# A change to a kernel

A Trainium2 kernel in Tile. Each change is traced through the code before it is run; then its result is given, and at the end why.

## The inputs

From the reference program:

~~~python
D_MODEL = 1024
BATCH = 1
SEQ = 512
DEPTH = 1
N_GROUPS = 4
GROUP_WIDTH = D_MODEL // N_GROUPS
HEAD_DIM = 64
GROUP_HEADS = GROUP_WIDTH // HEAD_DIM
CONV_CH = GROUP_WIDTH
CONV_WIDTH = 3
NSA_HEADS = GROUP_HEADS
CMP_LEN = 32
CMP_STRIDE = 16
SLC_LEN = 64
N_SLC = 16
WINDOW = 512
CMP_HIDDEN = GROUP_WIDTH
MLA_HEADS = GROUP_HEADS
Q_LORA = 3 * GROUP_WIDTH // 4
KV_LORA = GROUP_WIDTH // 2
NOPE_DIM = HEAD_DIM
ROPE_DIM = HEAD_DIM // 2
V_DIM = HEAD_DIM
ROPE_THETA = 10000.0
SB_HEADS = GROUP_HEADS
N_BUCKETS = 32
MAX_DISTANCE = 128
D_FF = 4 * D_MODEL
Q_BLOCK = 128
EPS = 1e-6
A_SIZES = [CONV_CH] * 3
NSA_SIZES = [NSA_HEADS * HEAD_DIM] + [HEAD_DIM] * 6 + [3 * NSA_HEADS]
MLA_SIZES = [Q_LORA, KV_LORA, ROPE_DIM]
SB_SIZES = [SB_HEADS * HEAD_DIM] * 3
IN_SIZES = A_SIZES + NSA_SIZES + MLA_SIZES + SB_SIZES
IN_COLS = sum(IN_SIZES)
f32 = jnp.float32
MEM_LEN = 256
HG_HEADS = 4
HG_KEY_DIM = 128
HG_VAL_DIM = 128
HG_KW = HG_HEADS * HG_KEY_DIM
HG_CHUNK = 64
def setup_inputs(seed=0):
    out = dict(first_inputs(seed))
    for name, value in second_inputs(seed + 1).items():
        if name != "x":
            out[name + "_2"] = value
    return out
def setup_inputs(seed=0):
    import zlib
    import numpy as np
    out = dict(_drawn_inputs(seed))
    spreads = {}
    factors = {'conv_b': 6.658,
     'nsa_q_norm': 8.0,
     'nsa_k_norm': 8.0,
     'mla_q_a_norm': 7.111,
     'mla_kv_norm': 5.164,
     'mla_q_norm': 7.855,
     'mla_k_norm': 7.165,
     'out_norm_w': 3.592,
     'norm2_w': 3.543,
     'norm_mix_2': 8.0,
     'lower_bounds_2': 8.0,
     'hg_norm_2': 8.0,
     'attn_sink_2': 8.0,
     'norm_mem_2': 8.0,
     'norm_mem_kv_2': 8.0,
     'norm_ffn_2': 20.468,
     'conv_b_2': 56.433,
     'final_norm_2': 8.039}
    for name, (base, spread) in spreads.items():
        noise = np.random.default_rng([zlib.crc32(name.encode()), seed]).standard_normal(out[name].shape)
        drawn = base * np.exp(spread * noise) if base else spread * noise
        out[name] = __import__('jax').numpy.asarray(drawn.astype(out[name].dtype))
    for name, factor in factors.items():
        out[name] = (out[name] * factor).astype(out[name].dtype)
    return out
~~~

## The kernel

This version passes the check below. Parts that the changes do not touch are left out, as marked.

~~~python
import math
from contextlib import ExitStack
import numpy as np
import concourse.bacc as bacc
import concourse.bass as bass
import concourse.tile as tile
from concourse import mybir
from concourse.bass_utils import run_bass_kernel_spmd
F32 = mybir.dt.float32
F32R = mybir.dt.float32r
U8 = mybir.dt.uint8
I32 = mybir.dt.int32
AF = mybir.ActivationFunctionType
OP = mybir.AluOpType
AX = mybir.AxisListType
PSUM = bass.MemoryType.PSUM
DRAM = bass.MemoryType.DRAM
P = 128
S = 512
D = 1024
NT = S // P
# ... lines 22 to 30 left out
def shape_constants():
    c = {}
    ident = np.eye(P, dtype=np.float32)
# ... lines 34 to 118 left out
class HL:
    def __init__(self, hi, lo):
        self.hi, self.lo = hi, lo
    def __getitem__(self, ix):
        return HL(self.hi[ix], self.lo[ix])
class Kern:
# ... lines 125 to 135 left out
    def T(self, pool, shape, dt, tag, bufs=None):
        self.n += 1
        if "mem" in self.dbgd or self.memlog is not None:
            sz = 4
            for d in shape[1:]:
                sz *= d
            self.memlog.setdefault(id(pool), {})[tag] = (sz, bufs)
        kw = {} if bufs is None else {"bufs": bufs}
        return pool.tile(list(shape), dt, name=f"{tag}_{self.n}", tag=tag, **kw)
# ... lines 145 to 147 left out
    def vec(self, name, p=P):
        o, n = VEC[name]
        return self.vecs[:p, o:o + n]
    def mm3(self, out, a, b, start=True, stop=True, skip=False):
        mm = self.nc.tensor.matmul
        mm(out, a.hi, b.hi, start=start, stop=False, skip_group_check=skip)
        mm(out, a.hi, b.lo, start=False, stop=False, skip_group_check=skip)
        mm(out, a.lo, b.hi, start=False, stop=stop, skip_group_check=skip)
    def split(self, hl, src, scale=None, lo_eng=None, hi_eng=None):
        nc = self.nc
        if scale is None:
            nc.scalar.activation(hl.hi, src, AF.Copy)
            (lo_eng or nc.vector).tensor_sub(hl.lo, src, hl.hi.bitcast(F32))
        else:
            nc.scalar.activation(hl.hi, src, AF.Copy, scale=scale)
            nc.vector.scalar_tensor_tensor(hl.lo, src, scale, hl.hi.bitcast(F32),
                                           op0=OP.mult, op1=OP.subtract)
    def hl(self, pool, shape, tag, bufs=None):
        return HL(self.T(pool, shape, F32R, tag + "h", bufs), self.T(pool, shape, F32R, tag + "l", bufs))
# ... lines 167 to 192 left out
    def wunit(self, w, r0, nk, segs):
# ... lines 194 to 199 left out
        raw, hi, lo = (self.T(self.wp, [P, 1024], dt, tg, bufs)[:, :nk * n].rearrange("p (k c) -> p k c", c=n)
# ... lines 201 to 223 left out
    def ps(self, tag):
        if tag == "mm":
            return self.T(self.mmp, [P, 512], F32, tag, 4)
        if tag not in self.tags:
            tag = self.spare
        return self.T(self.axp, [P, 512], F32, tag, self.tags[tag])
    def tproj_g(self, H, w, segs, evac, N=S, row_order=None, r0=0, nxt=None):
        KT = len(H)
# ... lines 232 to 236 left out
        for ui, u in enumerate(units):
            nk = min(2, KT - u)
# ... lines 239 to 251 left out
    def nproj_g(self, H, w, segs, evac, ntok=NT, nxt=None):
        KT = len(H)
# ... lines 254 to 257 left out
        for ui, u in enumerate(units):
            nk = min(2, KT - u)
# ... lines 260 to 326 left out
        self.split(nm.H[k], x, scale=nm.w[:, k:k + 1])
# ... lines 328 to 387 left out
    def setup(self):
        nc, tc, ctx, A = self.nc, self.tc, self.ctx, self.A
        self.cp = cp = ctx.enter_context(tc.tile_pool(name="cp", bufs=1))
        self.xp = ctx.enter_context(tc.tile_pool(name="xp", bufs=1))
        self.sp = ctx.enter_context(tc.tile_pool(name="sp", bufs=2))
        self.wp = ctx.enter_context(tc.tile_pool(name="wp", bufs=3))
        self.hp = ctx.enter_context(tc.tile_pool(name="hp", bufs=1))
# ... lines 395 to 400 left out
        self.ident = cm[:, 0:P]
# ... lines 402 to 460 left out
    def mixers1(self):
        nc, tc, A = self.nc, self.tc, self.A
        w = A["w_in"][0]
        self.phase(L=2, pT=1, o=1)
        with tc.tile_pool(name="xin", bufs=1) as xin:
# ... lines 466 to 478 left out
        with tc.tile_pool(name="mx", bufs=1) as mp:
            self.mp = mp
            self.yT = [None] * 8
            sqk = [None] * 4
# ... lines 483 to 488 left out
            qN = self.T(mp, [P, NT, 256], F32, "qN")
            svN = self.T(mp, [P, NT, 256], F32, "svN")
            def ev_qv(t, b):
                nc.scalar.activation(qN[:, t, :], b[:, :256], AF.Copy, scale=nm.rs[:, t:t + 1])
                nc.vector.tensor_scalar(svN[:, t, :], b[:, 256:512], nm.rs[:, t:t + 1], None, op0=OP.mult)
# ... lines 494 to 497 left out
            def side():
# ... lines 499 to 510 left out
                def ev_kv(t, b):
                    nc.scalar.activation(kvN[:, t, :], b, AF.Copy, scale=nm.rs[:, t:t + 1])
                yield from self.nproj_g(nm.H, w, [(1152, 268)], ev_kv, nxt=(w, 0, 2, [(1420, 352)]))
                self.nsa_norms(mp, qN, kvN)
            def side2():
                def ev_ncv(t, b):
                    nc.scalar.activation(ncv[:, t, :], b, AF.Copy, scale=nm.rs[:, t:t + 1])
# ... lines 518 to 522 left out
                self.group_out(ySB, 3, "pT")
# ... lines 524 to 529 left out
                for h in range(4):
                    hd.append(self.mla_head(h, st["mla"]))
# ... lines 532 to 535 left out
                for k in (6, 7, 0):
                    self.yH[k] = HL(self.T(mp, [P, S], F32R, "mla_p", 3), self.T(mp, [P, S], F32R, "mla_t", 3))
                self.yH[1] = self.hl(mp, [P, S], "cB", 1)
                for k in (6, 7, 0, 1):
                    self.operand(k, slice(0, S))
                yield from self.residual_g(self.yH, A["w_out"][0], row_order=[3, 0], nxt=(A["w_out"][0], 256, 2, [(0, 512)]))
            hd = []
            self.fq.append(side())
            heads = [self.sb_head(mp, h, sqk, svN, ySB) for h in range(4)]
# ... lines 545 to 564 left out
            n = self.nsa_prep(mp, qN, st["kvN"])
# ... lines 566 to 575 left out
            self.operand(2, slice(0, S))
            self.operand(3, slice(0, S))
            self.drain()
            self.group_out(yM, 2, "pT", direct=True)
# ... lines 580 to 582 left out
    def rotary_tables(self):
# ... lines 584 to 594 left out
        nc.vector.tensor_scalar(ni, ang, 1.0 / (2.0 * math.pi), None, op0=OP.mult)
# ... lines 596 to 598 left out
        for c in (c1, c2, c3):
            nc.vector.scalar_tensor_tensor(ang, nf, -c, ang, op0=OP.mult, op1=OP.add)
        for sgn in (1.0, -1.0):
            nc.vector.tensor_scalar(nf, ang, sgn, math.pi, op0=OP.mult, op1=OP.is_gt)
            nc.vector.scalar_tensor_tensor(ang, nf, -sgn * 2.0 * math.pi, ang, op0=OP.mult, op1=OP.add)
# ... lines 604 to 608 left out
        nc.vector.tensor_scalar(self.rS[:, :, 0:8], self.rS[:, :, 8:16], -1.0, None, op0=OP.mult)
        nc.vector.scalar_tensor_tensor(nf, ang, -1.0, ang, op0=OP.mult, op1=OP.max)
        nc.vector.tensor_scalar(nf, nf, -1.0, 0.5 * math.pi, op0=OP.mult, op1=OP.add)
        keep(nc.scalar.activation(self.rC[:, :, 8:16], nf, AF.Sin))
        nc.vector.tensor_copy(self.rC[:, :, 0:8], self.rC[:, :, 8:16])
    def group_stats(self, pool, yN, g, n=NT):
# ... lines 615 to 620 left out
        for t in range(n):
            nc.vector.tensor_scalar(yN[:, t, :], yN[:, t, :], rs[:, t:t + 1], None, op0=OP.mult)
    def group_out(self, yN, g, tag, direct=False, t0=0, t1=NT):
        nc = self.nc
        cols = slice(t0 * P, t1 * P)
        for c in range(2):
            b = self.ps(tag)
            for t in range(t1 - t0):
                nc.tensor.transpose(b[:, t * P:(t + 1) * P], yN[:, t, c * P:(c + 1) * P], self.ident)
# ... lines 630 to 632 left out
            else:
                if self.yT[k] is None:
                    self.yT[k] = self.T(self.mp, [P, S], F32, f"yT{k}")
                nc.scalar.activation(self.yT[k][:, cols], b[:, :(t1 - t0) * P], AF.Copy)
    def operand(self, k, cols, src=None):
        if self.yH[k] is None:
            self.yH[k] = self.hl(self.hp, [P, S], f"H{ {2: 6, 3: 7}.get(k, k)}", 1)
        self.split(self.yH[k][:, cols], self.yT[k][:, cols] if src is None else src,
                   scale=self.vec("on")[:, k:k + 1])
    def junk(self, pool):
        return self.T(pool, [P, 256], F32, "junk", 1)
    def attend(self, pool, logits, nk, v, o, s, tags=("sba", "sbe", "pT"), bound=None, done=None):
        nc = self.nc
        st = {}
        def first():
            L = logits()
            nm = self.T(pool, [P, 1], F32, tags[0] + "m", 6)
            nc.vector.tensor_reduce(nm, L[:, :nk], axis=AX.X, op=OP.max, negate=True)
# ... lines 651 to 653 left out
            nc.scalar.activation(p[:, :nk], L[:, :nk], AF.Exp, bias=nm, accum_out=s())
        def second():
            b = self.ps(tags[2])
            for t in range(nk // P):
                nc.tensor.transpose(b[:, t * P:(t + 1) * P], st["p"][:, t * P:(t + 1) * P], self.ident)
            pT = st["pT"] = self.T(pool, [P, 512], F32, tags[1], 3)
            self.evn += 1
            if self.evn % 2:
                nc.scalar.activation(pT[:, :nk], b[:, :nk], AF.Copy)
            else:
                nc.vector.tensor_copy(pT[:, :nk], b[:, :nk])
        def third():
            nt = nk // P
            for t in range(nt):
                nc.tensor.matmul(o(), st["pT"][:, t * P:(t + 1) * P], v(t), start=(t == 0), stop=(t == nt - 1))
            if done is not None:
                done()
        return first, second, third
    def trans_hl(self, pool, tiles, rows, scale, tag, bufs=1, ps="tr"):
        nc = self.nc
        b = self.ps(ps)
        for t, a in enumerate(tiles):
            nc.tensor.transpose(b[:rows, t * P:(t + 1) * P], a, self.ident)
        n = len(tiles) * P
# ... lines 678 to 683 stand in the diff
        hs = slice((h % 2) * 64, (h % 2) * 64 + 64)
        q, k = sqk[h // 2], sqk[2 + h // 2]
        bank = {0: 0, 1: 1, 2: 2, 3: 1}
        widths = [512, 512, 256]
        def R(kt, t, q0=None):
            o = 384 if kt == 3 else 0
            q0 = kt if q0 is None else q0
            return t[bank[kt]][:, o + (q0 - kt) * P: o + (NT - kt) * P]
# ... lines 692 to 695 left out
        def first():
            st["z"] = z = [self.ps('L'), self.ps('L'), self.ps('pT')]
            for kt in (0, 1, 3, 2):
                self.mm3(R(kt, z), k[hs, kt * P:(kt + 1) * P], q[hs, kt * P:S], start=(kt != 3), stop=True, skip=True)
            st["hi"], st["lo"] = [], []
            for i in range(3):
# ... lines 702 to 704 left out
                nc.scalar.activation(e, e, AF.Exp, scale=-1.0)
# ... lines 706 to 708 left out
                hl = self.hl(mp, [P, 512], "sbL", 3)
                self.split(hl[:, :n], e)
                st["hi"].append(hl.hi)
                st["lo"].append(hl.lo)
        def second():
            z = st["z"]
            for kt in range(NT):
                for m, j in [(self.trir, kt)] + [(self.negr, j) for j in range(kt + 1, NT)]:
                    for src in (st["hi"], st["lo"]):
                        nc.tensor.matmul(R(kt, z, j), m, R(j, src), start=False, stop=True, skip_group_check=True)
            st["a"] = []
            for i in range(3):
# ... lines 721 to 723 left out
                st["a"].append(a)
        def third():
# ... lines 726 to 730 left out
            nc.scalar.activation(ySB[:, :, h * 64:(h + 1) * 64], ov, AF.Copy)
        return first, second, third
    def conv(self, mp, nm, w):
        nc = self.nc
        v = [None] * 2
        def ev_cu(c, b):
# ... lines 737 to 744 left out
            cw = self.vec(f"cw{c}")
            y = self.yT[c] = self.T(self.mp, [P, S], F32, f"yT{c}", 1)
            nc.vector.tensor_scalar(y, v[c], cw[:, 2:3], self.vec("cb")[:, c:c + 1], op0=OP.mult, op1=OP.add)
            for sh in (1, 2):
                nc.vector.scalar_tensor_tensor(y[:, sh:], v[c][:, :S - sh], cw[:, 2 - sh:3 - sh], y[:, sh:],
                                               op0=OP.mult, op1=OP.add)
# ... lines 751 to 775 left out
    def nsa_norms(self, mp, qN, kvN):
        nc = self.nc
        ss = self.T(mp, [P, NT, 6], F32, "nss", 1)
        for t in (0, 2):
            sq = self.T(mp, [P, 2, 256], F32, "ev", 2)
            nc.scalar.activation(sq, qN[:, t:t + 2], AF.Square)
            nc.vector.tensor_reduce(ss[:, t:t + 2, 0:4], sq.rearrange("p t (h d) -> p t h d", d=64), axis=AX.X, op=OP.add)
        kview = kvN[:, :, 0:256].rearrange("p t (b c) -> p t b c", b=2)[:, :, :, 0:64]
        sqk = self.T(mp, [P, NT, 2, 64], F32, "ev", 2)
        nc.scalar.activation(sqk, kview, AF.Square)
        nc.vector.tensor_reduce(ss[:, :, 4:6], sqk, axis=AX.X, op=OP.add)
        rr = self.T(mp, [P, NT, 6], F32, "nrr", 1)
        self.rsqrt_mean(mp, rr, ss, 1.0 / 64, "nrr")
        for t in range(NT):
            qv = qN[:, t, :].rearrange("p (h d) -> p h d", d=64)
            nc.vector.tensor_mul(qv, qv, rr[:, t, 0:4].unsqueeze(2).to_broadcast([P, 4, 64]))
        for br in range(2):
            kb = kview[:, :, br, :]
            nc.vector.tensor_mul(kb, kb, rr[:, :, 4 + br:5 + br].to_broadcast([P, NT, 64]))
    def nsa_prep(self, mp, qN, kvN):
# ... lines 796 to 801 left out
        b = self.ps('pT')
# ... lines 803 to 810 left out
        TB = []
        for hp in range(2):
            Tf = self.T(mp, [P, 2, 256], F32, "sba", 3)
            nc.sync.dma_start(Tf, bass.AP(scr.tensor, scr.offset + hp * 2 * OHN + 1, [[1, P], [OHN, 2], [1, 256]]))
            tb = self.hl(mp, [P, 2, 256], "sbL", 3)
            self.split(tb, bass.AP(Tf.tensor, Tf.offset + 255, [Tf.ap[0], [256, 2], [-1, 256]]))
# ... lines 817 to 820 left out
                nc.gpsimd.tensor_copy(Tc[:, i, 2 * hp:2 * hp + 2, n0:n1 + 1],
                                      bass.AP(Tf.tensor, Tf.offset + 16 * (14 - s0),
                                              [Tf.ap[0], [256, 2], [-16, n1 - n0 + 1]]))
                if n0 > 0:
                    nc.gpsimd.memset(Tc[:, i, 2 * hp:2 * hp + 2, :n0], 0.0)
        kview = kvN[:, :, 0:256].rearrange("p t (b c) -> p t b c", b=2)[:, :, :, 0:64]
        wq = self.T(mp, [P, 1], F32, "wq8", 1)
        nc.vector.tensor_scalar(wq, self.vec("nsaq"), 0.125, None, op0=OP.mult)
# ... lines 829 to 835 stand in the diff
            nc.gpsimd.tensor_copy(kd[:, :, 0, :], kview[:, :, br, :])
            nc.gpsimd.tensor_copy(kd[:, :, 1, :], kview[:, :, br, :])
            self.fill(3)
            kT.append(self.trans_hl(mp, [kd[:, t].rearrange("p a d -> p (a d)") for t in range(NT)], P,
                                    self.vec(f"nsak{br + 1}"), f"sqk{2 + br}", ps="pT"))
        g = self.T(mp, [P, NT, 12], F32, "ng", 1)
        nc.scalar.activation(g, kvN[:, :, 256:268], AF.Exp, scale=-1.0)
        nc.vector.tensor_scalar(g, g, 1.0, None, op0=OP.add)
        nc.vector.reciprocal(g, g)
        gv = g.rearrange("p t (h b) -> p t b h", b=3)
        return qT, kT, gv, TB, Tc
    def nsa_units(self, mp, qts, kvN, prep, out):
        nc = self.nc
        qT, kT, gv, TB, Tc, kcT, vbd = prep
        units = []
        def nop():
            pass
        def tile_units(qt):
            qs = slice(qt * P, (qt + 1) * P)
            nk = (qt + 1) * P
# ... lines 856 to 863 stand in the diff
                nc.vector.tensor_reduce(mc, lc, axis=AX.X, op=OP.max)
                nc.vector.tensor_scalar(mc, mc, -1.0e20, None, op0=OP.max)
                nc.vector.tensor_sub(lc, lc, mc.unsqueeze(2).to_broadcast([P, 4, 32]))
                nc.scalar.activation(lc, lc, AF.Exp)
                sc = self.T(mp, [P, 4], F32, "nsc", 2)
                nc.vector.tensor_reduce(sc, lc, axis=AX.X, op=OP.add)
                nc.vector.tensor_scalar(sc, sc, 1.0e-30, None, op0=OP.max)
                nc.vector.reciprocal(sc, sc)
                nc.vector.tensor_mul(sc, sc, gv[:, qt, 0, :])
                nc.vector.tensor_mul(lc, lc, sc.unsqueeze(2).to_broadcast([P, 4, 32]))
            def c_second():
                b = self.ps('pT')
                nc.tensor.transpose(b[:, :P], st["lc"].rearrange("p h n -> p (h n)"), self.ident)
                pc = st["pc"] = self.T(mp, [P, P], F32, "npc", 1)
                nc.scalar.activation(pc, b[:, :P], AF.Copy)
            def c_third():
                oc = self.ps('pT')
                nc.tensor.matmul(oc[:, :256], st["pc"], vbd, start=True, stop=True)
                st["y"] = self.T(mp, [P, 1, 256], F32, "yq", 2)
                nc.scalar.activation(st["y"][:, 0, :], oc[:, :256], AF.Copy)
            def o(br, h):
                if "ov" not in st:
                    st["ov"] = self.ps('o').rearrange("p (b h d) -> p b h d", b=2, h=4)
                return st["ov"][:, br, h, :]
            def s(br, h):
                if "s" not in st:
# ... lines 890 to 898 stand in the diff
                    Lb, tb = L[:, nk - 256:nk], TB[h]
                nc.tensor.matmul(Lb, self.identr, tb.hi, start=False, stop=True, skip_group_check=True)
                nc.tensor.matmul(Lb, self.identr, tb.lo, start=False, stop=True, skip_group_check=True)
                return L
            def done():
                cf = self.T(mp, [P, 2, 4], F32, "ncf", 2)
                nc.vector.reciprocal(cf, st["s"])
                nc.vector.tensor_mul(cf, cf, gv[:, qt, 1:3, :])
# ... lines 907 to 909 left out
                for br in range(2):
                    nc.gpsimd.tensor_add(y, y, ob[:, br].rearrange("p h d -> p (h d)"))
                self.group_stats(mp, st["y"], 1, 1)
            group = (lambda: None, lambda: self.group_out(st["y"], 1, "pT", t0=qt, t1=qt + 1),
                     lambda: None)
            units.append((c_first, nop, nop))
            first = len(units)
            for br in range(2):
                for h in range(4):
                    vo = 64 + br * 128
                    units.append(self.attend(mp, lambda br=br, h=h: logits(br, h), nk,
                                             lambda t, vo=vo: kvN[:, t, vo:vo + 64], lambda br=br, h=h: o(br, h),
                                             lambda br=br, h=h: s(br, h), done=done if (br, h) == (1, 3) else None))
            units.insert(first + 4, (nop, c_second, c_third))
            return group
        for i, qt in enumerate(qts):
# ... lines 926 to 932 left out
    def compress_hidden(self, mp, AK, AV, out, nxt):
        nc, A = self.nc, self.A
        hid = self.ps('mm')
        for t, (src, off) in enumerate(((AK, 0), (AV, 1))):
            blk = self.T(mp, [P, 16, 32], F32, "ev", 2)
            nc.gpsimd.memset(blk[:, :, 31:32], 0.0)
            for half in range(2):
                v = src[:, 16 * half:16 * half + 496].rearrange("p (n l) -> p l n", l=16)
                v = v.rearrange("p (l two) n -> p l two n", two=2)[:, :, off, :]
                ps = self.vec(f"pos{t}")[:, 8 * half:8 * half + 8]
                nc.vector.tensor_add(blk[:, 8 * half:8 * half + 8, 0:31], v, ps.unsqueeze(2).to_broadcast([P, 8, 31]))
            B = self.hl(mp, [P, 16, 32], "cB", 1)
            self.split(B, blk)
            for u in range(4):
# ... lines 947 to 949 left out
                for k in range(4):
                    l = 4 * u + k
                    self.mm3(hid[:32, t * 256:(t + 1) * 256], B[:, l, :], W[:, k, :], start=(l == 0), stop=(l == 15))
# ... lines 953 to 955 left out
        nc.scalar.activation(e, hid[:32, :], AF.Copy)
        out["hid"] = e
    def compress_out(self, mp, out):
        nc, A = self.nc, self.A
        e = out["hid"]
        b = self.ps('L')
        for j in range(4):
            nc.tensor.transpose(b[:, j * 32:(j + 1) * 32], e[:, j * P:(j + 1) * P], self.ident[:32, :32])
        z = b[:, :P].rearrange("p (j n) -> p j n", n=32)
        hT = self.T(mp, [P, 4, 32], F32, "chT", 1)
        nc.scalar.activation(hT, z, AF.Exp, scale=-1.0)
# ... lines 967 to 972 left out
        kv = self.ps('L')
# ... lines 974 to 979 left out
        ss = self.T(mp, [32, 1], F32, "css", 1)
        nc.scalar.activation(sq, kv[:32, :64], AF.Square, accum_out=ss)
        rs = self.T(mp, [32, 1], F32, "crs", 1)
        self.rsqrt_mean(mp, rs, ss, 1.0 / 64, "crs")
        for a in range(2):
            nc.vector.tensor_scalar(kn[:, a * 64:(a + 1) * 64], kv[:32, :64], rs, None, op0=OP.mult)
        yield
        vn = self.T(mp, [32, 64], F32, "cvn", 1)
# ... lines 988 to 999 stand in the diff
            nc.sync.dma_start(vbd[h * 32:h * 32 + 31, h * 64:(h + 1) * 64], vn[:31, :])
        out["comp"] = kcT, vbd
        yield
    def mla_stats(self, mp, ncv):
        nc = self.nc
        ss = self.T(mp, [P, NT, 2], F32, "mss", 1)
        for t in range(NT):
            nc.scalar.activation(self.junk(mp)[:, :192], ncv[:, t, :192], AF.Square, accum_out=ss[:, t, 0:1])
            nc.scalar.activation(self.junk(mp)[:, :128], ncv[:, t, 192:320], AF.Square, accum_out=ss[:, t, 1:2])
        nc.vector.tensor_scalar(ss[:, :, 0:1], ss[:, :, 0:1], 128.0 / 192.0, None, op0=OP.mult)
        rr = self.T(mp, [P, NT, 2], F32, "mrr", 1)
        self.rsqrt_mean(mp, rr, ss, 1.0 / 128, "mrr")
        for t in range(NT):
            nc.vector.tensor_scalar(ncv[:, t, 0:192], ncv[:, t, 0:192], rr[:, t, 0:1], None, op0=OP.mult)
            nc.vector.tensor_scalar(ncv[:, t, 192:320], ncv[:, t, 192:320], rr[:, t, 1:2], None, op0=OP.mult)
    def mla_trans(self, mp, ncv):
        nc = self.nc
        r = []
        for c0, n, wn in ((0, P, "qa0"), (P, 64, "qa1"), (192, P, "kva")):
            b = self.ps("mm")
            for t in range(NT):
                nc.tensor.transpose(b[:n, t * P:(t + 1) * P], ncv[:, t, c0:c0 + n], self.ident)
            hl = HL(self.T(mp, [P, S], F32R, "mla_p", 3), self.T(mp, [P, S], F32R, "mla_t", 3))
            self.split(hl[:n], b[:n, :], scale=self.vec(wn, n))
            r.append(hl[:n])
        return r
    def mla_proj(self, mp, ncv, cq, out):
        nc, A = self.nc, self.A
        qN = [self.T(self.xp, [P, 4, 96], F32, f"x{t}") for t in range(NT)]
        kN = [self.T(self.xp, [P, 4, 96], F32, f"x{NT + t}") for t in range(NT)]
        vN = self.T(mp, [P, NT, 4, 64], F32, "yN", 2)
        def ev_q(t, b):
            nc.scalar.activation(qN[t].rearrange("p h d -> p (h d)"), b, AF.Copy)
        def ev_kv(t, b):
            bv = b.rearrange("p (h d) -> p h d", d=P)
            nc.scalar.activation(kN[t][:, :, 0:64], bv[:, :, 0:64], AF.Copy)
# ... lines 1036 to 1038 left out
        wq = self.T(mp, [P, 1], F32, "mwq", 1)
        nc.vector.tensor_scalar(wq, self.vec("mq"), 96.0 ** -0.5, None, op0=OP.mult)
        out["mla"] = qN, kN, vN, wq
    def mla_rope(self, mp, ncv, m):
        nc = self.nc
        qN, kN, vN, wq = m
# ... lines 1045 to 1051 left out
        for t in range(NT):
            rope(qN[t][:, :, 64:96], t, 4)
# ... lines 1054 to 1057 left out
        for a, x in enumerate((qN, kN)):
# ... lines 1059 to 1064 left out
        for a, x in enumerate((qN, kN)):
            for t in range(NT):
                nc.vector.tensor_mul(x[t], x[t], rr2[:, a, t].unsqueeze(2).to_broadcast([P, 4, 96]))
    def mla_head(self, h, prep):
        qN, kN, vN, wq = prep
        qT = self.trans_hl(self.hp, [qN[t][:, h, :] for t in range(NT)], 96, wq[:96], f"H{2 * h}", ps="mm")
        kT = self.trans_hl(self.hp, [kN[t][:, h, :] for t in range(NT)], 96, self.vec("mk", 96), f"H{2 * h + 1}", ps="mm")
        return qT, kT
    def mla_units(self, mp, hd, prep, yN):
        nc = self.nc
        units = []
        def head(h):
            st = {}
            def logits(qt):
                nk = (qt + 1) * P
                qT, kT = hd[h]
                L = self.ps("L")
                self.mm3(L[:, :nk], qT[:96, qt * P:nk], kT[:96, 0:nk])
                nc.tensor.matmul(L[:, nk - P:nk], self.identr, self.causr, start=False, stop=True, skip_group_check=True)
                return L
# ... lines 1085 to 1097 left out
            for qt in range(NT):
                units.append(self.attend(mp, lambda qt=qt: logits(qt), (qt + 1) * P, lambda t: prep["mla"][2][:, t, h, :],
                                         lambda qt=qt: o(qt), lambda qt=qt: s(qt), ("sba", "sbe", "pT"),
# ... lines 1101 to 1104 left out
    def ffn1(self):
# ... lines 1106 to 1109 left out
        with tc.tile_pool(name="ffn1", bufs=1) as fp:
            for half in range(2):
                h = [None] * 16
                for gq in range(4):
                    def ev(c, b):
                        j = 4 * gq + c
                        r = self.T(self.sp, [P, S], F32, "nsq", 2)
                        nc.vector.scalar_tensor_tensor(r, b, 0.0, nm.R, op0=OP.max, op1=OP.mult)
                        nc.scalar.activation(r, r, AF.Square)
                        h[j] = self.hl(fp, [P, S], f"h{j}")
                        self.split(h[j], r)
# ... lines 1121 to 1127 left out
    def mixers2(self):
# ... lines 1129 to 1131 left out
        with tc.tile_pool(name="b2", bufs=1) as bp:
            self.phase(lv=2, tr=1, o=1)
            v = self.T(bp, [P, NT, 512], F32, "v8")
            def ev_v(t, b):
                nc.scalar.activation(v[:, t, :], b, AF.Copy, scale=nm.rs[:, t:t + 1])
# ... lines 1137 to 1140 left out
            qkv = self.T(bp, [P, NT, 768], F32, "qkv")
            with tc.tile_pool(name="gla", bufs=1) as gp:
# ... lines 1143 to 1146 left out
                def ev_g(t, b):
                    z = self.T(gp, [P, S], F32, "ev", 2)
                    nc.scalar.activation(z, b, AF.Copy, scale=nm.rs[:, t:t + 1])
                    nc.scalar.activation(g[:, t, :], z, AF.Sigmoid)
                    nc.gpsimd.tensor_mul(g[:, t, :], g[:, t, :], z)
                def ev_qkv(o, n):
                    def f(t, b):
                        nc.scalar.activation(qkv[:, t, o:o + n], b, AF.Copy, scale=nm.rs[:, t:t + 1])
# ... lines 1155 to 1176 left out
                self.fq.append(side())
                for h in range(4):
                    while st["n"] <= h:
                        self.fill(1)
                    for lv, _ in enumerate(self.gla_head(gp, h, st, v)):
# ... lines 1182 to 1195 left out
            self.phase(L=2, o=1, pT=1)
            with tc.tile_pool(name="win", bufs=1) as wp:
                oN, units = self.window(wp, qkv)
# ... lines 1199 to 1216 left out
                self.fq.append(side())
# ... lines 1218 to 1222 left out
                attT = [self.trans_hl(bp, [oN[:, t, c * P:(c + 1) * P] for t in range(NT)], P, None, f"rT{c}", ps="pT")
# ... lines 1224 to 1228 left out
                for half in range(2):
                    def ev_att(c, b):
# ... lines 1231 to 1234 left out
                        mH[k] = self.hl(self.hp, [P, S], f"H{k}", 1)
                        self.split(mH[k], M[k])
# ... lines 1237 to 1240 left out
    def gla_proj(self, gp, h, nm, w, lb, out, nxt):
# ... lines 1242 to 1247 left out
        def ev(c, b):
            z = self.T(gp, [P, S], F32, "ev", 2)
            nc.vector.tensor_mul(z, b, nm.R)
            if c == 0:
                nc.scalar.activation(qh, z, AF.Sigmoid)
                nc.vector.scalar_tensor_tensor(qh, z, 128.0 ** -0.5, qh, op0=OP.mult, op1=OP.mult)
            else:
# ... lines 1255 to 1258 left out
                nc.vector.tensor_scalar(f, z, om[:, h:h + 1], l[:, h:h + 1], op0=OP.mult, op1=OP.add)
                nc.vector.tensor_scalar(Y[:, dr, :], f, -1.0, 1.0, op0=OP.mult, op1=OP.add)
                nc.gpsimd.tensor_mul(X[:, 1 - dr, :], qh, f)
        yield from self.tproj_g(nm.H, w, [(h * P, P), (512 + h * P, P), (1024 + h * P, P)], ev, nxt=nxt)
    def gla_head(self, gp, h, st, v):
        nc = self.nc
        qh, X, Y, Tt = st[h]
        ks = self.T(gp, [P, S], F32, "gym", 2)
        nc.gpsimd.tensor_add(ks, Y[:, 0, :], Y[:, 1, :])
        Am = self.T(gp, [P, NT, S], F32, "gA", 1)
        b = self.ps('lv')
        for t in range(NT):
            ts_ = slice(t * P, (t + 1) * P)
            nc.tensor.matmul(b[:, ts_], ks[:, ts_], qh[:, ts_], start=True, stop=True)
        Av = bass.AP(Am.tensor, Am.offset, [Am.ap[0], [S + P, NT], [1, P]])
        nc.scalar.activation(Av, b.rearrange("p (t j) -> p t j", t=NT), AF.Copy)
# ... lines 1275 to 1279 left out
        while c < S:
            if c < P:
                b = self.ps('lv')
                ym = self.T(gp, [P, S], F32, "gym", 2)
                nc.scalar.activation(ym.rearrange("p (n a i) -> p n a i", a=2, i=c), mix(Y, c), AF.Copy)
# ... lines 1285 to 1289 left out
            elif c == P:
# ... lines 1291 to 1296 left out
                for t in range(NT):
                    u = t ^ 1
                    nc.scalar.activation(Am[:, t, u * P:(u + 1) * P], b[:, t * P:(t + 1) * P], AF.Copy)
            else:
                for d in range(2):
# ... lines 1302 to 1307 left out
                    nc.scalar.activation(Am[:, 2 * d:2 * d + 2, u:u + 256], b.rearrange("p (j n) -> p j n", j=2), AF.Copy)
# ... lines 1309 to 1331 left out
        nc.scalar.activation(oN, ov, AF.Copy)
# ... lines 1333 to 1339 left out
    def gla_out(self, bp, h, st, g, recT):
# ... lines 1341 to 1343 left out
        for t in range(NT):
            nc.vector.scalar_tensor_tensor(oN[:, t, :], oN[:, t, :], rs[:, t:t + 1], g[:, t, h * P:(h + 1) * P],
                                           op0=OP.mult, op1=OP.mult)
            nc.tensor.transpose(bt[:, t * P:(t + 1) * P], oN[:, t, :], self.ident)
        recT[h] = self.hl(bp, [P, S], f"rT{h}")
        self.split(recT[h], bt, scale=self.vec("hg")[:, h:h + 1])
    def window(self, wp, qkv):
        nc, A = self.nc, self.A
        snk = self.T(wp, [P, 8], F32, "snk")
        nc.sync.dma_start(snk, bass.AP(A["attn_sink_2"].tensor, A["attn_sink_2"].offset, [[0, P], [1, 8]]))
        nsnk = self.T(wp, [P, 8], F32, "nsnk")
        nc.vector.tensor_scalar(nsnk, snk, -1.0, None, op0=OP.mult)
        for t in range(NT):
            x = qkv[:, t, 0:640].rearrange("p (h d) -> p h d", d=64)
            u = self.T(wp, [P, 10, 16], F32, "wu", 2)
            for a in range(2):
                nc.vector.tensor_mul(u[:, :, 8 * a:8 * a + 8], x[:, :, 8 - 8 * a:16 - 8 * a],
                                     self.rS[:, t, 8 * a:8 * a + 8].unsqueeze(1).to_broadcast([P, 10, 8]))
            nc.vector.tensor_mul(x[:, :, 0:16], x[:, :, 0:16], self.rC[:, t, :].unsqueeze(1).to_broadcast([P, 10, 16]))
# ... lines 1363 to 1369 stand in the diff
            for a in range(2):
                nc.gpsimd.tensor_copy(kd[:, :, a, :], qkv[:, :, 512 + kh * 64:576 + kh * 64])
            kT.append(self.trans_hl(wp, [kd[:, t].rearrange("p a d -> p (a d)") for t in range(NT)], P, None, f"wk{kh}", ps="pT"))
        oN = self.T(wp, [P, NT, 512], F32, "oN")
        units = []
        def tile_units(i):
            k0, k1 = max(0, i - 1), min(NT, i + 2)
# ... lines 1377 to 1386 stand in the diff
                    nc.tensor.matmul(L[:, nk - P:nk], self.identr, self.causr, start=False, stop=True, skip_group_check=True)
                return L
            def bound(h, m):
                if "s" not in st:
                    st["s"] = self.T(wp, [P, 8], F32, "wsum", 2)
                    st["nm"] = self.T(wp, [P, 8], F32, "wnm", 2)
                nc.vector.tensor_scalar(st["nm"][:, h:h + 1], m, nsnk[:, h:h + 1], None, op0=OP.min)
                return st["nm"][:, h:h + 1]
# ... lines 1395 to 1398 left out
            def done():
                s = st["s"]
                es = self.T(wp, [P, 8], F32, "wes", 2)
# ... lines 1402 to 1407 left out
            for h in range(8):
                kh = h // 4
                units.append(self.attend(wp, lambda h=h: logits(h), nk,
                                         lambda t, kh=kh: qkv[:, k0 + t, 640 + kh * 64:704 + kh * 64],
                                         lambda h=h: o(h), lambda h=h: st["s"][:, h:h + 1], ("wp", "wpT", "pT"),
# ... lines 1413 to 1416 left out
    def memory(self):
        nc, tc, A = self.nc, self.tc, self.A
        self.phase(L=2, pt=1, o=1)
        wq, wkv, wo = A["w_mem_q_2"][0], A["w_mem_kv_2"][0], A["w_mem_o_2"][0]
        K, Q, O = [None] * 8, [None] * 8, [None] * 8
        with tc.tile_pool(name="mem", bufs=1) as kp:
            V = HL(self.T(kp, [P, 2, D], F32R, "Vh"), self.T(kp, [P, 2, D], F32R, "Vl"))
            mn = Kern.Norm()
            def prep():
                cols = []
                for c in range(4):
                    r = self.T(kp, [P, 2, 256], F32, f"mcol{c}", 1)
                    nc.sync.dma_start(r, A["mem_2"][0, :, c * 256:(c + 1) * 256].rearrange("(t p) c -> p t c", p=P))
                    cols.append(r)
                mn.N, mn.w, mn.k = 256, self.vec("nmkv"), 0
# ... lines 1432 to 1434 left out
                for k in range(8):
                    b = self.ps("L")
                    for t in range(2):
                        nc.tensor.transpose(b[:, t * P:(t + 1) * P], cols[k // 2][:, t, (k % 2) * P:(k % 2 + 1) * P],
                                            self.ident)
# ... lines 1440 to 1446 left out
            def proj_k(half, nxt):
                def ev_k(c, b):
# ... lines 1449 to 1451 left out
                    K[k] = self.hl(kp, [P, 256], f"K{k}")
                    self.split(K[k], t[:, :256])
                yield from self.tproj_g(mn.H, wkv, [(half * 512, 512)], ev_k, N=256, nxt=nxt)
            def proj_v(half, nxt):
                def ev_v(t, b):
                    self.split(V[:, t, half * 512:(half + 1) * 512], b, scale=mn.rs[:, t:t + 1])
                yield from self.nproj_g(mn.H, wkv, [(1024 + half * 512, 512)], ev_v, ntok=2, nxt=nxt)
            def proj_q(half, nxt):
                def ev_q(c, b):
                    k = 4 * half + c
                    t = self.T(self.sp, [P, S], F32, "nsq", 2)
                    nc.vector.scalar_tensor_tensor(t, b, 0.0625, nm.R, op0=OP.mult, op1=OP.mult)
                    Q[k] = self.hl(kp, [P, S], f"Q{k}")
                    self.split(Q[k], t)
                yield from self.tproj_g(nm.H, wq, [(half * 512, 512)], ev_q, nxt=nxt)
            def unit(h, qh):
                st = {}
                def first():
                    L = self.ps("L")
                    for i in range(2):
                        q0 = (2 * qh + i) * P
                        for d in range(2):
                            self.mm3(L[:, i * 256:(i + 1) * 256], Q[2 * h + d][:, q0:q0 + P], K[2 * h + d],
                                     start=(d == 0), stop=(d == 1), skip=True)
                    Lv = L.rearrange("p (i n) -> p i n", i=2)
# ... lines 1477 to 1484 left out
                def second():
                    b = self.ps("pt").rearrange("p (j q) -> p j q", j=2)
                    for j in range(2):
                        for i in range(2):
                            nc.tensor.transpose(b[:, j, i * P:(i + 1) * P], st["p"][:, i, j * P:(j + 1) * P], self.ident)
                    st["pT"] = self.hl(kp, [P, 2, 256], "mpT", 2)
                    self.split(st["pT"], b)
                def third():
                    o = self.ps("o").rearrange("p (d q) -> p d q", d=2)
                    for d in range(2):
                        c0 = h * 256 + d * P
                        for j in range(2):
                            self.mm3(o[:, d], V[:, j, c0:c0 + P], st["pT"][:, j], start=(j == 0), stop=(j == 1), skip=True)
                    for d in range(2):
                        k = 2 * h + d
                        if O[k] is None:
                            O[k] = self.hl(self.hp, [P, S], f"H{k}", 1)
                        self.split(O[k][:, qh * 256:(qh + 1) * 256], o[:, d])
                return first, second, third
            nm = self.nm4 = self.norm_begin(self.hp, "nmem")
            self.fq.append(prep())
            for i, _ in enumerate(self.residual_g(self.mix, A["w_mix_out_2"][0], "x3", nm, nxt=(wkv, 0, 2, [(0, 512)]),
# ... lines 1507 to 1512 left out
            uk, uq = (wkv, 0, 2, [(512, 512)]), (wq, 0, 2, [(512, 512)])
            uv = [(wkv, 0, 2, [(1024 + i * 512, 512)]) for i in range(2)]
            uo = [(wo, i * 512, 2, [(0, 512)]) for i in range(2)]
            for g in (proj_k(0, (wq, 0, 2, [(0, 512)])), proj_q(0, uq), proj_q(1, uv[0]), proj_v(0, uk)):
# ... lines 1517 to 1521 left out
            self.fq.append(self.residual_g(O[:4], wo, nxt=uo[1]))
# ... lines 1523 to 1526 left out
    def ffn2(self):
# ... lines 1528 to 1530 left out
        dw = [self.vec(f"dw{t}") for t in range(3)]
        db = self.vec("db")
        self.phase(o=4)
        with tc.tile_pool(name="ffn2", bufs=1) as fp:
            acc = self.T(self.sp, [P, S], F32, "nacc", 1)
            xw = [None] * 8
            for j0, nj in ((0, 12), (12, 10)):
                h = [None] * nj
                for jj in range(0, nj, 2):
                    us = [None, None]
                    def ev(c, b):
# ... lines 1542 to 1550 left out
                        nc.vector.tensor_scalar(y, z, dw[1][:, j:j + 1], db[:, j:j + 1], op0=OP.mult, op1=OP.add)
                        nc.vector.scalar_tensor_tensor(y[:, 1:], z[:, :S - 1], dw[0][:, j:j + 1], y[:, 1:],
                                                       op0=OP.mult, op1=OP.add)
                        nc.vector.scalar_tensor_tensor(y[:, :S - 1], z[:, 1:], dw[2][:, j:j + 1], y[:, :S - 1],
                                                       op0=OP.mult, op1=OP.add)
                        nc.scalar.activation(z, y, AF.Silu)
                        nc.gpsimd.tensor_mul(z, z, us[c])
                        h[jj + c] = self.hl(fp, [P, S], f"h{jj + c}")
                        self.split(h[jj + c], z)
                    o = (j0 + jj) * P
                    self.tproj(nm.H, A["w_up_2"][0], [(o, 256), (F + o, 256)], ev)
                def final(k):
# ... lines 1563 to 1568 left out
                    nc.vector.tensor_scalar(self.x[k], self.x[k], self.vec("nfin")[:, k:k + 1], None, op0=OP.mult)
                def turn(half):
                    r = [self.ps("o") for _ in range(NT)]
                    for c in range(4):
                        for t in range(NT):
                            nc.tensor.transpose(r[t][:, c * P:(c + 1) * P], self.x[half * 4 + c][:, t * P:(t + 1) * P],
                                                self.ident)
# ... lines 1576 to 1611 left out
~~~

## The check

Each version is built for the chip and then run in the instruction-level simulator with its race detector on. The run must end, and the outputs must be finite and agree with the reference within bounds. A version can fail by a data race, a semaphore race, a deadlock, NaN or inf, wrong values, a read of memory that it has not written, or a refusal by the build. The simulator fills memory that was never written with NaN and refuses most reads of bytes that still belong to an earlier tile. Tile gives a tile its slot at its first write; tiles of one tag take their slots in the order in which the code first writes them, while other ready work may be reordered; a deadlock over slots is found when the kernel is built. The race detector takes semaphore waits and drains, with what follows from them, as order. Queue order serves between TensorE's matmuls and transposes, except in the row-tile case below; on another engine it does not order a compute instruction's write after an earlier compute instruction's read, whatever the distance. It also counts as data races, when nothing orders them, two engines on one PSUM bank and 32-partition quadrant, reads included; two matmuls from different row tiles of one tiling mode into one bank and quadrant; and two Pool instructions in which different Q7 cores both read or both write the same 16 partitions, the cores being counted from each operand's start partition. A wait on an engine's compute instruction covers its earlier compute instructions. Most reads of SBUF or PSUM bytes last written under another tensor's name are refused, padding included.

## Change 1, to the kernel above

~~~diff
--- before.py
+++ after.py
@@ -678,6 +678,24 @@
         hl = self.hl(pool, [P, n], tag, bufs)
         self.split(hl[:rows], b[:rows, :n], scale=scale)
         return hl
+    def trans_pair(self, pool, tiles, scale, tag, ps="pT"):
+        nc = self.nc
+        b = self.ps(ps)
+        for t, a in enumerate(tiles):
+            nc.tensor.transpose(b[:, t * P:(t + 1) * P], a, self.ident)
+        r = []
+        for i, s in enumerate("hl"):
+            x = self.T(pool, [P, S], F32R, tag + s, 1)
+            own, oth = slice(i * 64, i * 64 + 64), slice(64 - i * 64, 128 - i * 64)
+            nc.scalar.activation(x[own], b[own], AF.Copy, scale=scale[own])
+            nc.vector.scalar_tensor_tensor(x[oth], b[own], scale[own], x[own].bitcast(F32),
+                                           op0=OP.mult, op1=OP.subtract)
+            r.append(x)
+        return r
+    def mm_pair(self, out, h, q, qs, k, ks):
+        hs = slice((h % 2) * 64, (h % 2) * 64 + 64)
+        self.nc.tensor.matmul(out, q[h][:, qs], k.hi[:, ks], start=True, stop=False)
+        self.nc.tensor.matmul(out, q[h][hs, qs], k.lo[hs, ks], start=False, stop=True)
     def sb_head(self, mp, h, sqk, svN, ySB):
         nc = self.nc
         st = {}
@@ -829,7 +847,7 @@
         qT = []
         for c in range(2):
             self.fill(1)
-            qT.append(self.trans_hl(mp, [qN[:, t, c * P:(c + 1) * P] for t in range(NT)], P, wq, f"sqk{c}", ps="pT"))
+            qT += self.trans_pair(mp, [qN[:, t, c * P:(c + 1) * P] for t in range(NT)], wq, f"sqk{c}")
         kT = []
         for br in range(2):
             kd = self.T(mp, [P, NT, 2, 64], F32, "ev", 2)
@@ -856,8 +874,8 @@
             st = {}
             def c_first():
                 Lc = self.ps('L')
-                for c in range(2):
-                    self.mm3(Lc[:, c * 64:(c + 1) * 64], qT[c][:, qs], kcT)
+                for h in range(4):
+                    self.mm_pair(Lc[:, h * 32:(h + 1) * 32], h, qT, qs, kcT, slice(0, 32))
                 lc = st["lc"] = self.T(mp, [P, 4, 32], F32, "nlc", 1)
                 nc.vector.tensor_add(lc, Lc[:, :P].rearrange("p (h n) -> p h n", n=32), Tc[:, qt])
                 mc = self.T(mp, [P, 4], F32, "nmc", 2)
@@ -890,9 +908,8 @@
                     st["s"] = self.T(mp, [P, 2, 4], F32, "nsum", 2)
                 return st["s"][:, br, h:h + 1]
             def logits(br, h):
-                hs = slice((h % 2) * 64, (h % 2) * 64 + 64)
                 L = self.ps('L')
-                self.mm3(L[:, :nk], qT[h // 2][hs, qs], kT[br][hs, 0:nk])
+                self.mm_pair(L[:, :nk], h, qT, qs, kT[br], slice(0, nk))
                 if qt == 0:
                     Lb, tb = L[:, 0:P], TB[h][:, P:256]
                 else:
@@ -988,12 +1005,8 @@
         nc.vector.tensor_copy(vn, kv[:32, 64:P])
         b2 = self.ps('L')
         nc.tensor.transpose(b2[:, :32], kn, self.ident[:32, :32])
-        kcT = self.hl(mp, [P, 64], "ckT", 1)
-        nc.vector.memset(kcT.hi.bitcast(F32), 0.0)
-        nc.vector.memset(kcT.lo.bitcast(F32), 0.0)
-        for a in range(2):
-            rw = slice(a * 64, (a + 1) * 64)
-            self.split(kcT[rw, a * 32:(a + 1) * 32], b2[rw, :32], scale=self.vec("nsak0")[rw])
+        kcT = self.hl(mp, [P, 32], "ckT", 1)
+        self.split(kcT, b2[:, :32], scale=self.vec("nsak0"))
         vbd = self.T(mp, [P, 256], F32, "vbd", 1)
         nc.gpsimd.memset(vbd, 0.0)
         for h in range(4):
@@ -1363,7 +1376,9 @@
             nc.vector.tensor_add(x[:, :, 0:16], x[:, :, 0:16], u)
         eighth = self.T(wp, [P, 1], F32, "w8")
         nc.vector.memset(eighth, 0.125)
-        qT = [self.trans_hl(wp, [qkv[:, t, c * P:(c + 1) * P] for t in range(NT)], P, eighth, f"wq{c}", ps="pT") for c in range(4)]
+        qT = []
+        for c in range(4):
+            qT += self.trans_pair(wp, [qkv[:, t, c * P:(c + 1) * P] for t in range(NT)], eighth, f"wq{c}")
         kT = []
         for kh in range(2):
             kd = self.T(wp, [P, NT, 2, 64], F32, "wkd", 1)
@@ -1377,10 +1392,8 @@
             nk = (k1 - k0) * P
             st = {}
             def logits(h):
-                c, kh = h // 2, h // 4
-                hs = slice((h % 2) * 64, (h % 2) * 64 + 64)
                 L = self.ps('L')
-                self.mm3(L[:, :nk], qT[c][hs, i * P:(i + 1) * P], kT[kh][hs, k0 * P:k1 * P])
+                self.mm_pair(L[:, :nk], h, qT, slice(i * P, (i + 1) * P), kT[h // 4], slice(k0 * P, k1 * P))
                 if i > 0:
                     nc.tensor.matmul(L[:, 0:P], self.identr, self.causupr, start=False, stop=True, skip_group_check=True)
                 if i < NT - 1:
~~~

### Trace

1. The hunks, in order.
- `trans_pair`: four transposes into one `pT` bank `b` [128,512]. It makes two F32R tiles `tag+"h"` and `tag+"l"`, [128,512], bufs 1. An ACT write goes to `x[own]` and a DVE write to `x[oth]`.
- `mm_pair`: two matmuls into `out`, one with K=128 and `start=True`, one with K=64 on partitions `hs` and `stop=True`.
- `nsa_prep`: `qT` becomes a flat list of 4 tiles, tags `sqk0h, sqk0l, sqk1h, sqk1l`.
- `c_first`: four `mm_pair` groups of 32 columns in one `L` bank.
- NSA `logits`: `mm_pair` replaces `mm3`.
- `compress_out`: `kcT` shrinks to [128,32], the memsets go, and one `split` covers 128 partitions.
- `window`: `qT` becomes 8 tiles `wq0h..wq3l`.
- Window `logits`: `mm_pair` with `kT[h // 4]`.

2. Layout of `trans_pair`. Partitions 0-63 of `b` hold head 2c and partitions 64-127 hold head 2c+1.
- i=0: own=0:64, oth=64:128. The tile gets hi of head 2c on 0-63 and lo on 64-127.
- i=1: own=64:128, oth=`slice(0,64)`. The tile gets hi of head 2c+1 on 64-127 and lo on 0-63.
- List index 2c+i equals h: `qT[0..3]` in NSA and `qT[0..7]` in window.

Both halves of each tile are written over all 512 columns before any matmul reads them. No unwritten byte is read.

3. Arithmetic of `mm_pair`. `kd[:, :, 0, :]` and `kd[:, :, 1, :]` receive the same keys, so `k.hi` repeats on both halves. The first matmul gives qhi·khi + qlo·khi. For h=0, `hs`=0:64 is the hi half. For h=1, `hs`=64:128 is again `own`. For h=7, `hs`=64:128 with `kT[1]`. The second matmul adds qhi·klo, so the three terms of `mm3` are all present.

For `kcT`, `for a in range(2)` fills both `kn[:, a * 64:(a + 1) * 64]` from `kv[:32, :64]`, so all 128 partitions of `b2[:, :32]` are written with duplicated keys. The removed code applied `nsak0[rw]` to both halves for different heads, which matches a duplicated vector. The values agree with the old ones.

4. Operand legality. `scalar_tensor_tensor(x[oth], b[own], scale[own], x[own]...)` has one PSUM tensor input, one SBUF tensor input and an SBUF pointer scalar.
- Do the SBUF inputs start apart? The Trainium skill's "VectorE: DVE Perf Modes" states that the back end compares the start partitions of the SBUF inputs, pointer scalar included. Here both start at 0 (i=0) or both at 64 (i=1).
- The output is not in that comparison. It starts at 64 or 0, a quadrant start, with 64 partitions.
- The hang needs two SBUF tensor inputs in different quadrants, and only one tensor input is in SBUF.
- The F32R output with an F32 bitcast input has the form `split` uses.
- In the K=64 matmul, `q[h][hs]` and `k.lo[hs]` start on the same partition.

The printed lines offer no ground for a refusal.

5. PSUM readers of `b`. ACT and DVE read `b[own]`. DVE also reads `x[own]`, which ACT writes, so a wait orders that pair. ACT for i=1 reads quadrants 2-3 while DVE for i=0 reads quadrants 0-1, and different quadrants do not collide. The next user of the `pT` slot waits on the release of `b`.

6. Slots and space. Tags and sizes of `sqk{c}h/l` and `wq{c}h/l` are unchanged at 2048 B per partition, bufs 1. `ckT` falls from 256 to 128 B. The first write of each tile is still the ACT copy, h then l. The two removed DVE memsets touched only `kcT`, and `split` now writes every byte of it. No slot cycle is added.

7. `start` flags in `c_first`. Each `start=True` clears the written-bits of the whole bank. Group h runs start then stop before group h+1 begins, and nothing accumulates onto columns 0:32 afterwards. The data stays, and `tensor_add` reads columns 0:128, all written. This closes.

8. Row tiles in `c_first`. All eight matmuls write the single tile `Lc`, one bank, partitions 0-127 (M=128, all four quadrants).

| # | h | rows | columns |
|---|---|---|---|
| 1 | 0 | 0-127 | 0:32 |
| 2 | 0 | 0-63 | 0:32 |
| 3 | 1 | 0-127 | 32:64 |
| 4 | 1 | 64-127 | 32:64 |
| 5 | 2 | 0-127 | 64:96 |
| 6 | 2 | 0-63 | 64:96 |
| 7 | 3 | 0-127 | 96:128 |
| 8 | 3 | 64-127 | 96:128 |

Matmuls 2 and 4 are both 64-row tiles, at positions 0 and 64, into one bank and the same quadrants. So are 4 and 6, and 6 and 8. The old loop used K=128 throughout, with zero-padded `kcT`, so this pairing is new.

What orders 2 before 4? Both are TensorE instructions on one tile, in disjoint columns. Matmul 4 reads `qT[1]` and `kcT.lo`, and any wait it carries is on ACT or DVE writes that do not follow from matmul 2. The only link is queue order.

The check states that queue order does not serve across row tiles. It counts two matmuls from different row tiles of one tiling mode into one bank and quadrant as a race. The Trainium skill's "PSUM — Partial Sum Buffer" says different row tiles cannot access one bank at the same time and leaves it to software to synchronize them, and that disjoint columns of a bank still collide.

Does matmul 3, full height, separate them? It is neither a semaphore wait nor a drain, the two things the detector takes as order. On silicon a full-array matmul between them may serialise the pair. The Trainium skill does not say, and the detector's stated rule gives no credit for it. The pair stands unordered at the first `c_first` that runs.

9. Row tiles in both `logits`. Each call takes a fresh `self.ps('L')`. For h=0 the bank gets K=128, then K=64 on rows 0-63, then the K=128 `identr` matmuls. For h=1 a new tile gets rows 64-127. One 64-row position appears per tile, and K=128 against K=64 is a different tiling mode.

With L=2 a bank is reused only after the release of the earlier tile. That release follows the DVE and ACT reads, which waited on its matmuls, so rows 0-63 and rows 64-127 on a recycled bank are ordered by waits. The bias matmuls with `start=False` find bits set over `:nk` and add. Nothing fails here.

10. Left out: lines 122-135 of the class head, lines 974-979 (allocation of `kn`) and lines 926-932. The finding in step 8 holds for any `qt`.

11. Weighing. Values, slots, written bytes and the DVE operands close in steps 2-7 and 9. The cross-partition DVE write leaves a small chance of refusal at build, with no printed rule behind it. The fault that follows from the printed lines is step 8: alternating 64-row tiles at rows 0 and 64 write the one `Lc` bank with only TensorE queue order between them, on every schedule. The remaining doubt is whether the detector lets the intervening K=128 matmul count as order. The forecast is a data race, a PSUM bank conflict in `c_first`.

Verdict before the run: it fails with a data race (chance of passing: 36 in 100).

### Result

The version failed with a data race.

~~~text
PsumBankConflict: PSUM bank conflict (core 0): PE WRITE(L_313_1498) and the earlier PE WRITE(L_313_1498) both use PSUM bank 5, partitions 0-31, and nothing orders them: the earlier instruction is PE instruction #693 and engine PE is only synchronized with PE instructions through #676. PSUM collision: two Tensor Engine matmuls from different row tiles (stationary operands at SBUF partitions 0 and 64, tiling mode 64x128) write the same PSUM bank quadrant (partitions 0-127 and 0-127) without ordering. The PE array runs different row tiles of one tiling mode concurrently; on trn2 this is NRT error 1004 (PSUM_COLLISION) at 4 or more fp32 columns per matmul and silently wrong sums at 1-2 columns.
Prior Instruction I-1500 :  PE Matmult wait:S[DVE_49]>=157 out=[dt.float32@L_313_1498_set:[[512, 128], [1, 32]]] in=[dt.float32r@ckTl_300_1421_set:[[32, 64], [1, 32]], dt.float32r@sqk0h_280_1358_set:[[512, 64], [1, 128]]] start_tensor_calc=False stop_tensor_calc=True tile_size=(64, 128) tile_position=(0, 0) 
Current Instruction I-1502 :  PE Matmult out=[dt.float32@L_313_1498_set+32:[[512, 128], [1, 32]]] in=[dt.float32r@ckTl_300_1421_set+2048:[[32, 64], [1, 32]], dt.float32r@sqk0l_281_1361_set+32768:[[512, 64], [1, 128]]] start_tensor_calc=False stop_tensor_calc=True tile_size=(64, 128) tile_position=(64, 0) 
~~~

## Trying a fix

Step 8 found this. I-1500 is its matmul 2 (`sqk0h`, `tile_position=(0, 0)`), I-1502 its matmul 4 (`sqk0l`, `tile_position=(64, 0)`), both `tile_size=(64, 128)` on `L_313_1498`. PE instruction #693 lies beyond the covered #676. Full-height `kcT.lo` operands remove both 64-row tiles.

~~~diff
--- before.py
+++ after.py
@@ -876,5 +876,8 @@
                 Lc = self.ps('L')
                 for h in range(4):
-                    self.mm_pair(Lc[:, h * 32:(h + 1) * 32], h, qT, qs, kcT, slice(0, 32))
+                    lo0 = (h % 2) * 32
+                    Lh = Lc[:, h * 32:(h + 1) * 32]
+                    nc.tensor.matmul(Lh, qT[h][:, qs], kcT.hi, start=True, stop=False)
+                    nc.tensor.matmul(Lh, qT[h][:, qs], kcT.lo[:, lo0:lo0 + 32], start=False, stop=True)
                 lc = st["lc"] = self.T(mp, [P, 4, 32], F32, "nlc", 1)
                 nc.vector.tensor_add(lc, Lc[:, :P].rearrange("p (h n) -> p h n", n=32), Tc[:, qt])
@@ -1006,6 +1009,9 @@
         b2 = self.ps('L')
         nc.tensor.transpose(b2[:, :32], kn, self.ident[:32, :32])
-        kcT = self.hl(mp, [P, 32], "ckT", 1)
-        self.split(kcT, b2[:, :32], scale=self.vec("nsak0"))
+        kcT = HL(self.T(mp, [P, 32], F32R, "ckTh", 1), self.T(mp, [P, 64], F32R, "ckTl", 1))
+        nc.vector.memset(kcT.lo.bitcast(F32), 0.0)
+        for a in range(2):
+            rw = slice(a * 64, (a + 1) * 64)
+            self.split(HL(kcT.hi[rw], kcT.lo[rw, a * 32:(a + 1) * 32]), b2[rw, :32], scale=self.vec("nsak0")[rw])
         vbd = self.T(mp, [P, 256], F32, "vbd", 1)
         nc.gpsimd.memset(vbd, 0.0)
~~~

All eight matmuls of `c_first` now have K=128, so no two row tiles share `Lc`. The block-diagonal `kcT.lo` gives even heads klo on rows 0-63 and odd heads klo on rows 64-127, against qhi, while the zeros cancel qlo. `ckTl` takes 256 bytes again, as before the change. Both `logits` keep one 64-row position per bank. The main risk is a fault in the later window code, which the first run may never have reached. Chance of passing: 88 in 100.

The patched version passed the check.

The run confirms that full-height operands in `c_first` pass the check; the patched version was not run on a chip. The patch cures the fault. It gives up `mm_pair` there, the narrow `kcT.lo` and the removal of its `memset`. "one 64-row position per bank" holds per tile: a recycled bank can see the other position, ordered by the slot's release. No other printed place needs mending, and neither hunk was tested alone.

## Why change 1 failed

The check's own rule decides the case: queue order does not serve between TensorE instructions across row tiles, so different row tiles of one tiling mode need a wait or an explicit drain before they write one bank and quadrant. The Trainium skill's "PSUM — Partial Sum Buffer" likewise leaves that ordering to software. Before the change the zero-padded `kcT` kept every matmul of this loop at full height.

On a chip an overlap at 32 columns would raise error 1004 (not run).

The trace in hindsight. Step 8 decided it. Two side statements do not match the printed code, though neither bears on the verdict. Step 6 says that the first write of each tile is still the ACT copy, but in the old code `split` first wrote each `l` tile of `qT` with `nc.vector.scalar_tensor_tensor`; the order h then l is unchanged. Step 10 counts lines 122-135 as left out, while the marker leaves out only 125 to 135.

The result settles the doubt of steps 8 and 11: the detector gave the intervening K=128 matmul no credit as order. The build accepted the DVE write to `x[oth]`, which closes the refusal doubt of steps 4 and 11. Step 9 is borne out in the simulator only, since the patched version changes neither `logits`; it relied on `L=2` and slot release. Step 3 rested on the left-out allocation of `kn` and on the left-out contents of `nsak0`, `nsak1` and `nsak2`. Equal keys in both halves are not enough for its claim that `k.hi` repeats: the old code used only a head's own half, while the full-height matmul now multiplies qlo by khi scaled with the other half's entries, so these vectors must hold the same 64 values twice. The patched version keeps this need, and its passed value check agrees with it.

To carry over. When a change makes matmuls contract over part of the 128 partitions from different starts, such as 64 partitions from 0 and from 64, list every matmul into each PSUM tile with its row start and height. Two different row tiles of one tiling mode on one bank and quadrant need, for example, separate tiles, a wait or an explicit drain between them, or full-height operands, and neither disjoint columns nor a K=128 matmul between them satisfies the check.
